# A change to a kernel

A Trainium2 kernel in raw Bass. Each change is traced through the code before it is run; then its result is given, and at the end why.

## The inputs

From the reference program:

~~~python
D_MODEL = 1024
BATCH = 1
SEQ = 256
DEPTH = 2
N_META = 16
RWKV_HEAD_DIM = 64
RWKV_WIDTH = D_MODEL // 4
RWKV_HEADS = RWKV_WIDTH // RWKV_HEAD_DIM
DECAY_LORA = 32
AAA_LORA = 32
GATE_LORA = 64
DIFF_QK_DIM = 64
DIFF_V_DIM = 2 * DIFF_QK_DIM
DIFF_WIDTH = D_MODEL // 2
DIFF_HEADS = DIFF_WIDTH // DIFF_V_DIM
CONV_WIDTH = D_MODEL - RWKV_WIDTH - DIFF_WIDTH
CONV_K = 3
ROPE_THETA = 500000.0
ROPE_DIM = DIFF_QK_DIM // 4
Q_BLOCK = 128
D_FF = 2816
N_EXPERTS = 8
TOP_K = 2
MOE_BLOCK = 256
N_DENSE = (DEPTH + 1) // 2
N_MOE = DEPTH // 2
NORM_EPS = 1e-6
RWKV_GN_EPS = 64e-5
SUBLN_EPS = 1e-5
NEG_INF = -1e30
RWKV_COLS = 3 * RWKV_WIDTH + DECAY_LORA + AAA_LORA + GATE_LORA
DIFF_COLS = 2 * DIFF_HEADS * 2 * DIFF_QK_DIM + DIFF_HEADS * DIFF_V_DIM
CONV_COLS = 3 * CONV_WIDTH
IN_COLS = RWKV_COLS + DIFF_COLS + CONV_COLS
kernel_name = "hymba_rwkv7_diffattn_shortconv_moe"
~~~

The reference program's inputs, by name, type and shape:

~~~text
x: float32 [1, 256, 1024]
meta_tokens: float32 [16, 1024]
mix_norm_g: float32 [2, 1024]
w_in: float32 [2, 1024, 3200]
tm_mu: float32 [2, 896]
tm_w0: float32 [2, 256]
tm_w_decay_up: float32 [2, 32, 256]
tm_a0: float32 [2, 256]
tm_w_a_up: float32 [2, 32, 256]
tm_w_g_up: float32 [2, 64, 256]
tm_k_k: float32 [2, 256]
tm_k_a: float32 [2, 256]
tm_r_k: float32 [2, 4, 64]
tm_gn_g: float32 [2, 256]
tm_gn_b: float32 [2, 256]
da_q_norm_g: float32 [2, 64]
da_k_norm_g: float32 [2, 64]
da_lambda_q1: float32 [2, 64]
da_lambda_k1: float32 [2, 64]
da_lambda_q2: float32 [2, 64]
da_lambda_k2: float32 [2, 64]
da_subln_g: float32 [2, 128]
sc_conv_w: float32 [2, 3, 256]
w_out: float32 [2, 1024, 1024]
ffn_norm_g: float32 [2, 1024]
ffn_w_gate: float32 [1, 1024, 2816]
ffn_w_up: float32 [1, 1024, 2816]
ffn_w_down: float32 [1, 2816, 1024]
router_w: float32 [1, 1024, 8]
moe_w_gate: float32 [1, 8, 1024, 2816]
moe_w_up: float32 [1, 8, 1024, 2816]
moe_w_down: float32 [1, 8, 2816, 1024]
~~~

## The kernel

This version passes the check below. Parts that the changes do not touch are left out, as marked.

~~~python
import math
from collections import namedtuple
from contextlib import ExitStack
import numpy as np
import concourse.bass as bass
from concourse import mybir
F32 = mybir.dt.float32
F32R = mybir.dt.float32r
I32 = mybir.dt.int32
U32 = mybir.dt.uint32
ALU = mybir.AluOpType
ACT = mybir.ActivationFunctionType
AXX = mybir.AxisListType.X
P = 128
D = 1024
DC = D // P
SEQ = 256
META = 16
T = SEQ + META
TILES = [(0, 128), (128, 128), (256, 16)]
OUT_TILES = [(META, 128), (META + 128, 128)]
NT = len(OUT_TILES)
# ... lines 23 to 26 left out
FF = 2816
FC = FF // P
NE = 8
TOPK = 2
IN_COLS = 3200
# ... lines 32 to 38 left out
CAP = 96
MAXO = (SEQ * TOPK) // CAP
NIT = NE + MAXO + 1
NFLAG = NE * (-(-SEQ // CAP) - 1)
SMALL_RING = 5
BIG_RING = 6
PARTS = 3
IN_PARTS = 2
SLOT = 2048
PIECE = 2 * P
# ... lines 49 to 55 left out
CONSTS = ["ident", "ones", "blk", "rope", "m16t", "m16", "moff", "m32s", "m32i", "causal", "tri"]
# ... lines 57 to 88 left out
def build(nc, A, out):
    ctx = ExitStack()
    with ctx:
        def sb(name, shape, dt=F32):
            return ctx.enter_context(nc.sbuf_tensor(name, shape, dt))
        def sems(*names):
            return namedtuple("Semaphores", names)(*(ctx.enter_context(nc.semaphore(n)) for n in names))
        ps = ctx.enter_context(nc.psum_tensor("ps", [P, 8, 512], F32))
        hT = sb("hT", [P, DC, T])
# ... lines 98 to 102 left out
        wide = CAP * -(-SEQ // CAP)
        cst = sb("cst", [P, P * len(CONSTS) + 3 * T + wide])
        C = namedtuple("Tables", CONSTS)(*(cst[:, P * k:P * k + P] for k in range(len(CONSTS))))
        o = P * len(CONSTS)
        cosT, sinT, resetT = (cst[:, o + k * T:o + (k + 1) * T] for k in range(3))
        iotaT = cst[:, o + 3 * T:o + 3 * T + wide]
        epsT = sb("epsT", [P, 3])
        msT = sb("msT", [P, 4 * T])
        rsT = sb("rsT", [P, 4 * T])
        small = sb("small", [P, 64])
# ... lines 113 to 133 left out
        sqT = carve(DC, T)
        used[0] = o_at = -(-used[0] // 8) * 8
        oT = carve(DC, T)
# ... lines 137 to 182 left out
        xm_hi, xm_lo = carve_parts("xm_hi", DC, CAP), carve_parts("xm_lo", DC, CAP)
# ... lines 184 to 189 left out
        oneh = carve(NT, CAP)
        gsel = carve(NT, 1)
        gslot = carve(1)
        lgS, sel, posx, gates, oh1, oh2, top8 = (carve(NT, NE) for _ in range(7))
# ... lines 194 to 197 left out
        tab = sb("tab", [1, 2, NIT], I32)
# ... lines 199 to 221 left out
        MIXN, FFNN = -(-IN_COLS // PIECE) + D // PIECE, 3 * FF // PIECE
        STATIC = 2 * MIXN + FFNN
        slot_of, prior, filled = [], [], [0] * BIG_RING
        last = [None] * BIG_RING
        load_value = []
# ... lines 227 to 239 left out
        per_item = [len(range(s, FFNN, BIG_RING)) for s in range(BIG_RING)]
        assert FFNN % PARTS == 0
        loaded = [ctx.enter_context(nc.semaphore(f"piece_in_slot{s}")) for s in range(BIG_RING)]
        S = sems(
            "consts_in", "params_act", "params_pool", "x_in", "lora_w_in", "out_stored", "router_in",
            "eps_set", "pads_zero", "vcol_mm", "vcol_ready", "vhalf_ready", "dve_chain", "pool_chain",
            "x_mm", "h_ready", "sq_ready", "nsum_mm", "root_ready", "kk_max", "rs_ready", "hn_ready",
            "proj_mm", "proj_act", "proj_dve",
            "shift_d", "hx_ready", "lora_act", "lora_sig", "lora_mm", "lora_out",
# ... lines 249 to 266 left out
        def freed(k):
            if MIXN <= k < MIXN + FFNN:
                return S.lo_ready, k - MIXN + 1
            l, q = (0, k) if k < MIXN else (1, k - MIXN - FFNN)
            n_in = -(-IN_COLS // PIECE)
# ... lines 272 to 287 left out
        def together(one, other):
            going = [one, other]
            while going:
                going = [g for g in going if next(g, "end") != "end"]
# ... lines 292 to 297 stand in the diff
                (A0, A["tm_a0"].rearrange("l (c p) -> (l c) p", p=P)),
                (KK, A["tm_k_k"].rearrange("l (c p) -> (l c) p", p=P)),
                (KA, A["tm_k_a"].rearrange("l (c p) -> (l c) p", p=P)),
                (RK, A["tm_r_k"].rearrange("l (c a) n -> (l c) (a n)", a=2)),
# ... lines 302 to 310 left out
        def _(sp):
# ... lines 312 to 319 left out
            for stage in (mixer_loads(0),
                          ffn_loads(A["ffn_w_gate"][0], A["ffn_w_up"][0], A["ffn_w_down"][0]),
                          mixer_loads(1)):
                for src, width in stage:
# ... lines 324 to 326 left out
                    if MIXN <= k < MIXN + FFNN and SMALL_RING <= s:
                        sp.wait_ge(S.h_ready, 2 * DC)
                    dst = slot(s)[:, 0:width].rearrange("p (c n) -> p c n", c=src.shape[1])
                    sp.dma_start(dst, src).then_inc(loaded[s], 16)
                    k += 1
            def item_loads(i, expert, first, end):
                pieces = list(ffn_loads(*(A[n][0, expert] for n in ("moe_w_gate", "moe_w_up", "moe_w_down"))))
                for j in range(first, end):
                    src = pieces[j][0]
                    if j != 2 * FFNN // 3:
                        after = item_prior[j + 1 if j + 1 == 2 * FFNN // 3 else j]
                        sp.wait_ge(S.lo_ready, i * FFNN + (FFNN + after + 1))
                    dst = slot(j % BIG_RING).rearrange("p (c n) -> p c n", c=src.shape[1])
                    sp.dma_start(dst, src).then_inc(loaded[j % BIG_RING], 16)
            sp.wait_ge(S.wout_mm, 2 * DC)
            item_loads(0, 0, 0, PARTS)
            with sp.Fori(0, NE - 1) as i:
                item_loads(i, i, PARTS, SMALL_RING)
                sp.wait_ge(S.h_ready, 4 * DC)
                item_loads(i, i, SMALL_RING, FFNN)
                item_loads(i + 1, i + 1, 0, PARTS)
            sp.wait_ge(S.table_ready, 1)
# ... lines 349 to 360 left out
        def _(pool):
# ... lines 362 to 370 left out
            for first, half, src in halves:
                row = DEPTH * first
                pool.dma_start(vrow[row:row + DEPTH, 64 * half:64 * half + 64], src).then_inc(S.params_pool, 16)
            for k, eps in enumerate((NORM_EPS, GN_EPS, SUB_EPS)):
                pool.memset(epsT[:, k:k + 1], eps).then_inc(S.eps_set, 1)
            for l in range(DEPTH):
                pool.wait_ge(S.h_ready, DC * (2 * l + 1))
# ... lines 378 to 381 left out
                pool.tensor_tensor(sqT[:, 0:7, :], prev(RWKV_CH, 1, 7), cur(RWKV_CH, 7),
                                   ALU.subtract).then_inc(S.shift_d, 1)
# ... lines 384 to 395 left out
                pool.tensor_tensor(oT[:, 6:8, :], oT[:, 6:8, :], cur(BG_CH, 2), ALU.mult).then_inc(S.oc_ready, 1)
                qk_cosine(l, 1)
        @block.scalar
        def _(act):
            for first, src in tall:
                row = DEPTH * first
# ... lines 402 to 405 left out
            def lambdas():
                act.wait_ge(S.lam_mm, 2)
                act.activation(small[:, 2:4], ps[:, 3, 0:2], ACT.Exp).then_inc(S.lam_exp, 1)
                act.activation(small[:, 4:6], ps[:, 4, 0:2], ACT.Exp).then_inc(S.lam_exp, 1)
            def squares(idx):
                for k in range(2):
                    act.wait_ge(S.h_ready, DC * idx + 4 * (k + 1))
                    act.activation(sqT[:, 4 * k:4 * k + 4, :], hT[:, 4 * k:4 * k + 4, :],
                                   ACT.Square).then_inc(S.sq_ready, 1)
            def inverse_root(dst, tmp, src, scale, eps, logged, done, k):
                bias = {} if eps is None else {"bias": epsT[:, eps:eps + 1]}
                act.activation(tmp, src, ACT.Ln, scale=scale, **bias).then_inc(logged, 1)
                act.wait_ge(logged, k)
                act.activation(dst, tmp, ACT.Exp, scale=-0.5).then_inc(done, 1)
            def chunked(x, n):
# ... lines 421 to 427 stand in the diff
                act.wait_ge(loaded[slot_of[k]], 16 * load_value[k])
                if q >= IN_PARTS:
                    act.wait_ge(S.proj_mm, NCH * l + 2 * (q - IN_PARTS) + 2)
                act.activation(wp_hi[:, q % IN_PARTS, 0:DC * n], slot(slot_of[k])[:, 0:DC * n],
# ... lines 432 to 509 left out
            def attention(l):
                def squares_gains(k):
                    act.activation(sqT[:, 4 * k:4 * k + 4, :], cur(Q_CH + 4 * k, 4), ACT.Square).then_inc(S.qk_sq, 1)
# ... lines 513 to 534 left out
                for u in range(14):
# ... lines 536 to 547 left out
                    if u >= 4 and u % 3 == 1:
                        h = u // 3 - 1
                        act.wait_ge(S.ob_mm, 4 * l + h + 1)
                        inverse_root(rsT[:, h * T:h * T + T], msT[:, h * T:h * T + T], ps[:, 3, 0:T], 1.0 / P, 2,
                                     S.ob_root, S.ob_inv, 4 * l + h + 1)
                    yield
            def output(l, h):
# ... lines 555 to 557 left out
                act.activation(sqT[:, h, :], oat[:, h, :], ACT.Square).then_inc(S.osq_ready, 1)
            def high(g, slot_no, value, parts):
                act.wait_ge(loaded[slot_no], value)
                if parts is not None:
                    act.wait_ge(S.parts_used, parts)
                act.activation(w_hi[:, g % PARTS, :], slot(slot_no), ACT.Copy).then_inc(S.hi_ready, 1)
# ... lines 564 to 569 stand in the diff
                    act.wait_ge(S.h_ready, DC * (2 * l + 1))
                squares(2 * l)
                in_high(l, 0)
                norm_root(2 * l)
# ... lines 574 to 584 left out
                for n in range(0, NCH, 2):
# ... lines 586 to 593 left out
                    if n == 16:
# ... lines 595 to 597 left out
                        inverse_root(rsT[:, 0:2 * T], msT[:, 0:2 * T], msT[:, 0:2 * T], 1.0, None, S.root_ready,
                                     S.rs_ready, NORMS * l + 2)
                together(rwkv(l), attention(l))
                squares(2 * l + 1)
                if l == 0:
# ... lines 603 to 609 left out
                    for j in range(FFNN):
# ... lines 611 to 617 left out
                        if j + PARTS < FFNN:
                            dense_high(j + PARTS)
                        if j % 2 and s < FC // 2:
                            act.wait_ge(S.hid_prod, s + 1)
                            act.activation(hd_hi[:, 2 * s:2 * s + 2, :], hmd[:, s % 2],
# ... lines 623 to 632 stand in the diff
                n = OUT_TILES[i][1]
                act.activation(hnTok[0:n, i, 0:512], ps[0:n, 2, :], ACT.Copy).then_inc(S.hntok_ready, 1)
                act.wait_ge(S.hntok_mm, k + 2)
# ... lines 636 to 642 stand in the diff
                    act.wait_ge(S.gather_mm, 2 * i + (half + 1))
                    act.activation(xm_hi[:, 4 * half:4 * half + 4, :],
                                   ps[:, 4 + half, 0:4 * CAP].rearrange("p (c t) -> p c t", c=4),
                                   ACT.Copy).then_inc(S.xm_hi_ready, 1)
            def slots_turned(i):
                act.wait_ge(S.oht_mm, i + 1)
                act.activation(ohT[0:CAP, :], ps[0:CAP, 6, 0:SEQ], ACT.Copy).then_inc(S.oht_ready, 1)
            gathered_high(0)
            slots_turned(0)
            act.wait_ge(S.table_ready, 1)
            n_items = act.value_load(ntab[0:1, 0:1], min_val=NE, max_val=NE + MAXO)
            act.preload_act_table(ACT.Silu)
            with act.Fori(0, n_items) as i:
                for j in range(FFNN):
                    s = j // 2
                    if j + PARTS < FFNN:
                        item_high(i, j + PARTS)
                    elif j < FFNN - 1:
                        item_high(i + 1, j + PARTS - FFNN)
                    if j % 2 and s < FC // 2:
                        act.wait_ge(S.parts_used, i * FFNN + (FFNN + j + 1))
# ... lines 664 to 672 left out
                act.wait_ge(S.parts_used, i * FFNN + 2 * FFNN)
                for z in range(2):
                    act.activation(y_hi[0:CAP, 512 * z:512 * z + 512], ps[0:CAP, 6 + z, :], ACT.Copy,
                                   scale=gslot[0:CAP, :]).then_inc(S.y_hi_ready, 1)
# ... lines 677 to 684 left out
        def _(dve):
# ... lines 686 to 692 left out
            def norm(idx, g):
                l = idx // 2
                dve.wait_ge(S.rs_ready, NORMS * l + (1 if idx % 2 == 0 else NORMS))
# ... lines 696 to 698 left out
            def in_low(l, q):
                k, n = (MIXN + FFNN) * l + q, min(PIECE, IN_COLS - PIECE * q)
                dve.wait_ge(S.wp_hi_ready, (NCH // 2 + 1) * l + q + 1)
                dve.tensor_tensor(wp_lo[:, q % IN_PARTS, 0:DC * n], slot(slot_of[k])[:, 0:DC * n],
                                  wp_hi[:, q % IN_PARTS, 0:DC * n], ALU.subtract).then_inc(S.wp_lo_ready, 1)
            def hx(l, c):
                dve.scalar_tensor_tensor(out=hxT[:, c, :], in0=sqT[:, c, :], scalar=vc(l, MU + c),
                                         in1=cur(c)[:, 0, :], op0=ALU.mult, op1=ALU.add).then_inc(S.hx_ready, 1)
            R, K, V = hxT[:, 0:2, :], hxT[:, 2:4, :], hxT[:, 4:6, :]
            def prep(l, n):
# ... lines 709 to 711 left out
                if n == 7:
# ... lines 713 to 715 left out
                    dve.tensor_scalar(lora[64:128, :], lora[64:128, :], 0.5, 0.5, ALU.mult,
                                      ALU.add).then_inc(S.lora_sig, 1)
# ... lines 718 to 744 left out
                if n == 17:
# ... lines 746 to 749 left out
                    dve.wait_ge(S.rs_ready, NORMS * l + 2)
# ... lines 751 to 776 left out
            def matrices(l, i):
# ... lines 778 to 780 left out
                def half(k):
# ... lines 782 to 793 left out
                dve.tensor_tensor(qm[0:n, :, 0:n], mt16[0:n, :, 0:n], bc(C.ident[0:n, 0:n], 4),
                                  ALU.add).then_inc(S.q1_ready, 1)
# ... lines 796 to 798 left out
                def add_to_q(need, have):
# ... lines 800 to 802 left out
                    dve.tensor_tensor(qm[0:n, :, 0:n], quad(6, n), qm[0:n, :, 0:n], ALU.add).then_inc(S.lvl_dve, 1)
# ... lines 804 to 833 left out
            def chain(l):
                dve.wait_ge(S.wt_act, 6 * l + 6)
                for c in range(NCHUNK):
# ... lines 837 to 854 left out
                    else:
                        step(dve.tensor_tensor(pst, stT[:, c], tail(PtT[:, :, CH * c + CH - 1], NR), ALU.mult))
                        dve.wait_ge(S.st_mm, 8 * l + c + 1)
                        dve.tensor_tensor(stT[:, c + 1], new, pst, ALU.add).then_inc(S.st_ready, 1)
                    dve.wait_ge(S.st_ready, 8 * l + c + 1)
                    yield
            def group_norm(l):
                dve.wait_ge(S.gn_mm, 2 * l + 1)
                dve.scalar_tensor_tensor(out=eT, in0=ps[:, 4:6, 0:T], scalar=-1.0 / NR, in1=eT, op0=ALU.mult,
                                         op1=ALU.add).then_inc(S.gn_cent, 1)
# ... lines 865 to 871 left out
                dve.tensor_tensor(oT[:, 0:2, :], eT, gT, ALU.mult).then_inc(S.oa_ready, 1)
                yield
            def qk_norm_rope(l, k):
# ... lines 875 to 882 left out
                dve.wait_ge(S.rs_ready, NORMS * l + 3 + k)
# ... lines 884 to 892 left out
            def softmax(l):
                def normalised(h):
                    at = slice(h * T, h * T + T)
                    dve.wait_ge(S.ob_inv, 4 * l + h + 1)
                    dve.scalar_tensor_tensor(out=oT[:, 2 + h, :], in0=oat[:, h, :], scalar=small[:, 8 + l:9 + l],
                                             in1=rsT[:, at], op0=ALU.mult, op1=ALU.mult).then_inc(S.ob_ready, 1)
# ... lines 899 to 906 left out
                def difference(u):
# ... lines 908 to 916 left out
                    dve.scalar_tensor_tensor(out=pd[0:n, b, 0:m], in0=prob[0:n, b, 0, 0:m], scalar=stat[0:n, b, 2:3],
                                             in1=scaled[0:n, 0:m], op0=ALU.mult,
                                             op1=ALU.subtract).then_inc(S.pd_ready, 1)
# ... lines 920 to 944 left out
            def low(g, slot_no):
                dve.tensor_tensor(w_lo[:, g % PARTS, :], slot(slot_no), w_hi[:, g % PARTS, :],
                                  ALU.subtract).then_inc(S.lo_ready, 1)
# ... lines 948 to 950 left out
            def item_low(i, j):
                dve.wait_ge(S.hi_ready, i * FFNN + (FFNN + j + 1))
                low(j, j % BIG_RING)
            for c in range(DC):
                dve.wait_ge(S.x_mm, c + 1)
                dve.tensor_copy(hT[:, c, :], ps[:, c % 2, 0:T]).then_inc(S.h_ready, 1)
# ... lines 957 to 960 left out
            for l in range(DEPTH):
# ... lines 962 to 964 left out
                dve.tensor_tensor(small[:, l:l + 1], vc(l, LAMQ), vc(l, LAMK), ALU.mult).then_inc(S.lam_prod, 1)
            def lambdas():
                dve.wait_ge(S.lam_exp, 2)
                step(dve.tensor_tensor(small[:, 6:8], small[:, 2:4], small[:, 4:6], ALU.subtract))
                for l in range(DEPTH):
                    step(dve.tensor_scalar(small[:, 6 + l:7 + l], small[:, 6 + l:7 + l], LAM_INIT[l], None, ALU.add))
            for l in range(DEPTH):
# ... lines 972 to 974 left out
                for c in range(DC):
                    dve.wait_ge(S.xp_hi_ready, DC * l + c + 1)
                    dve.tensor_tensor(xp_lo[:, c, :], hnT[:, c, :], xp_hi[:, c, :],
                                      ALU.subtract).then_inc(S.xp_lo_ready, 1)
# ... lines 979 to 983 left out
                    dve.tensor_copy(projT[:, n, 2:T + 2], ps[:, 1, 0:T]).then_inc(S.proj_dve, 1)
                    if n // 2 + IN_PARTS <= NCH // 2:
                        in_low(l, n // 2 + IN_PARTS)
                    prep(l, n)
# ... lines 988 to 994 stand in the diff
                if l == 0:
                    for c in range(DC):
                        dve.wait_ge(S.xd_hi_ready, c + 1)
                        dve.tensor_tensor(xd_lo[:, c, :], hnT[:, c, :], xd_hi[:, c, :],
                                          ALU.subtract).then_inc(S.xd_lo_ready, 1)
                    dense_low(1)
                    dense_low(2)
                    for j in range(FFNN):
# ... lines 1003 to 1008 left out
                        if j + PARTS < FFNN:
                            dense_low(j + PARTS)
                        if j % 2 and s < FC // 2:
                            dve.wait_ge(S.hd_hi_ready, s + 1)
                            dve.tensor_tensor(hd_lo[:, 2 * s:2 * s + 2, :], hmd[:, s % 2], hd_hi[:, 2 * s:2 * s + 2, :],
                                              ALU.subtract).then_inc(S.hd_lo_ready, 1)
                    for c in range(DC):
                        if c < DC - 1:
                            dve.wait_ge(S.down_mm, c + 1)
# ... lines 1018 to 1023 stand in the diff
                step(dve.max(top8[:, i, :], lgS[:, i, :]))
                step(dve.max_index(idx8[:, i, :], top8[:, i, :], lgS[:, i, :]))
            dve.tensor_tensor(gw[:, :, 1], top8[:, :, 1], top8[:, :, 0], ALU.subtract).then_inc(S.gap_ready, 1)
            step(dve.tensor_copy(fidx, idx8[:, :, 0:2]))
            for j, oh in ((0, oh1), (1, oh2)):
                step(dve.tensor_tensor(oh, bc(iotaT[:, 0:NE], NT), tail(fidx[:, :, j], NE), ALU.is_equal))
            dve.tensor_tensor(sel, oh1, oh2, ALU.add).then_inc(S.sel_ready, 1)
            dve.wait_ge(S.gap_exp, 1)
            step(dve.tensor_scalar(gw[:, :, 0], gw[:, :, 1], 1.0, None, ALU.add))
            step(dve.reciprocal(gw[:, :, 0], gw[:, :, 0]))
            step(dve.tensor_tensor(gw[:, :, 1], gw[:, :, 1], gw[:, :, 0], ALU.mult))
            for j, oh in ((0, oh1), (1, oh2)):
                step(dve.tensor_tensor(oh, oh, tail(gw[:, :, j], NE), ALU.mult))
            step(dve.tensor_tensor(gates, oh1, oh2, ALU.add))
            dve.wait_ge(S.pos_mm, 1)
# ... lines 1039 to 1045 stand in the diff
                step(dve.tensor_copy(ev[0:1, NE * r:NE * r + NE], iotaT[0:1, 0:NE]))
                step(dve.memset(ov[0:1, NE * r:NE * r + NE], float(CAP * (r + 1))))
            step(dve.tensor_tensor_scan(incl[0:1, :], C.ones[0:1, 0:NFLAG], flag[0:1, :], 0.0, ALU.mult, ALU.add))
            step(dve.memset(fsum[:], 0.0))
            step(dve.tensor_scalar(fsum[0:1, 1, NIT - 1:NIT], incl[0:1, NFLAG - 1:NFLAG], float(NE), None, ALU.add))
# ... lines 1051 to 1053 left out
            step(dve.tensor_tensor(eqg[0:1], bc(incl[0:1, :], MAXO), tail(iotaT[0:1, 1:1 + MAXO], NFLAG), ALU.is_equal))
            step(dve.tensor_copy(fsum[0:1, 0, 0:NE], iotaT[0:1, 0:NE]))
            for row, values in ((0, ev), (1, ov)):
                step(dve.tensor_tensor(pick[0:1], eqg[0:1], bc(values[0:1, :], MAXO), ALU.mult))
# ... lines 1058 to 1086 stand in the diff
                    s = j // 2
                    if j + PARTS < FFNN:
                        item_low(i, j + PARTS)
                    elif j + PARTS == FFNN:
                        item_low(i + 1, 0)
                    if j == FC + 2:
                        one_hot(i + 1)
                    if j % 2 and s < FC // 2:
                        dve.wait_ge(S.msilu_ready, i * (FC // 2) + (s + 1))
                        dve.tensor_tensor(hmTok[0:CAP, s % 2, :], ps[0:CAP, 2 + s % 2, 0:PIECE], sgm[0:CAP, s % 2, :],
                                          ALU.mult).then_inc(S.mhid_prod, 1)
                    if j % 2 and 1 <= s <= FC // 2:
                        dve.wait_ge(S.hm_hi_ready, i * (FC // 2) + s)
                        dve.tensor_tensor(hm_lo[:, 2 * s - 2:2 * s, :],
                                          ps[:, 4 + (s - 1) % 2, 0:2 * CAP].rearrange("p (c t) -> p c t", c=2),
                                          hm_hi[:, 2 * s - 2:2 * s, :], ALU.subtract).then_inc(S.hm_lo_ready, 1)
                for z in range(2):
                    dve.wait_ge(S.y_hi_ready, 2 * i + (z + 1))
                    dve.scalar_tensor_tensor(out=y_lo[0:CAP, 512 * z:512 * z + 512], in0=ps[0:CAP, 6 + z, :],
                                             scalar=gslot[0:CAP, :], in1=y_hi[0:CAP, 512 * z:512 * z + 512],
                                             op0=ALU.mult, op1=ALU.subtract).then_inc(S.y_lo_ready, 1)
                item_low(i + 1, 1)
                gathered_low(i + 1)
                for c in range(DC):
                    dve.wait_ge(S.scat_mm, DC * i + (c + 1))
                    dve.tensor_tensor(hT[:, c, META:T], ps[:, c % 4, 0:SEQ], hT[:, c, META:T],
                                      ALU.add).then_inc(S.h_item, 1)
                slot_gates(i + 1)
                item_low(i + 1, 2)
            for i, (t0, n) in enumerate(OUT_TILES):
# ... lines 1117 to 1119 left out
        def _(pe):
            mm = pe.matmul
            def group(out, pairs, start=True, stop=True, **kw):
                pairs = list(pairs)
                for k, (a, b) in enumerate(pairs):
                    ins = mm(out, a, b, start=start and k == 0, stop=stop and k == len(pairs) - 1, **kw)
                return ins
            def piece_view(k, n):
                return slot(slot_of[k])[:, 0:DC * n].rearrange("p (c n) -> p c n", c=DC)
            def norm_sum(idx):
# ... lines 1130 to 1136 stand in the diff
                width = min(PIECE, IN_COLS - PIECE * q)
                w = [x[:, q % IN_PARTS, 0:DC * width].rearrange("p (c n) -> p c n", c=DC) for x in (wp_hi, wp_lo)]
                if n % 2 == 0:
                    pe.wait_ge(S.wp_lo_ready, (NCH // 2 + 1) * l + q + 1)
# ... lines 1141 to 1150 left out
            def rwkv_lora(l):
# ... lines 1152 to 1154 left out
                for k, (a, b) in enumerate(((0, 32), (32, 64), (64, 128))):
                    for p in range(2):
                        ins = mm(ps[:, 2 + 2 * k + p, 0:T], lora_w[a:b, P * p:P * p + P], lora[a:b, :],
# ... lines 1158 to 1178 left out
            def matrices(l, i):
# ... lines 1180 to 1192 left out
                def half(k):
# ... lines 1194 to 1264 left out
            def chain(l):
                pe.wait_ge(S.wt_act, 6 * l + 6)
                for c in range(NCHUNK):
# ... lines 1268 to 1278 left out
                    for h in range(4):
                        p, q = h // 2, 64 * (h % 2)
                        mm(ps[q:q + 64, 6, 64 * p:64 * p + 64], tokBK[r:r + n, i, 1, 64 * h:64 * h + 64],
                           tokAV[r:r + n, i, 1, 64 * h:64 * h + 64], start=p == 0, stop=False, skip_group_check=True)
                    pe.wait_ge(S.u_ready, NCHUNK * l + c + 1)
                    for h in range(4):
                        p, q = h // 2, 64 * (h % 2)
                        ins = mm(ps[q:q + 64, 6, 64 * p:64 * p + 64], tokBK[r:r + n, i, 0, 64 * h:64 * h + 64],
                                 uTok[r:r + n, i, 64 * h:64 * h + 64], start=False, stop=True, skip_group_check=True)
                    ins.then_inc(S.st_mm, 1)
                    yield
            def outputs(l):
                pe.wait_ge(S.u_ready, NCHUNK * (l + 1))
                for h in range(4):
                    p, q = h // 2, 64 * (h % 2)
                    for i, (t0, n) in enumerate(TILES):
                        mm(ps[q:q + 64, 4 + h, t0:t0 + n], tokAV[0:n, i, 1, 64 * h:64 * h + 64], rkm[i][0:n, h, 0:n],
                           start=i == 0, stop=False, skip_group_check=True)
                        mm(ps[q:q + 64, 4 + h, t0:t0 + n], uTok[0:n, i, 64 * h:64 * h + 64], rbm[i][0:n, h, 0:n],
                           start=False, stop=False, skip_group_check=True)
                    for c in range(1, NCHUNK):
                        t0, n = CH * c, min(CH, T - CH * c)
                        ins = mm(ps[q:q + 64, 4 + h, t0:t0 + n], stT[q:q + 64, c, p, :], RtT[q:q + 64, p, t0:t0 + n],
                                 start=False, stop=True, skip_group_check=True)
# ... lines 1303 to 1314 stand in the diff
                yield
                for i in range(3):
                    yield from matrices(l, i)
                yield from chain(l)
                yield from outputs(l)
            def attention(l):
                yield
                for i, (t0, n) in enumerate(TILES):
                    for h in range(4):
                        ins = pe.transpose(ps[0:n, i, P * h:P * h + P], cur(V_CH + h)[:, 0, t0:t0 + n], C.ident)
                    ins.then_inc(S.vt_mm, 1)
                yield
                for k in range(2):
# ... lines 1328 to 1332 left out
                    head_sums(0, sqT[:, 4 * k:4 * k + 4, :], S.qk_mm)
                    yield
                    pe.wait_ge(S.qg_ready, 8 * l + 4 * k + 4)
                    pe.wait_ge(S.root_ready, NORMS * l + 3 + k)
# ... lines 1337 to 1354 left out
                def turn(u):
# ... lines 1356 to 1360 left out
                    for k in range(i + 1):
                        k0, kn = TILES[k]
                        ins = pe.transpose(ps[0:kn, 2, P * k:P * k + n], pd[0:n, u % 2, k0:k0 + kn], C.ident[0:n, 0:n])
                    ins.then_inc(S.pt_mm, 1)
                def values(h):
# ... lines 1366 to 1368 left out
                    for k, (k0, kn) in enumerate(TILES):
                        ins = mm(ps[:, 3, k0:T], vTok[0:kn, k, P * h:P * h + P], pT[0:kn, k, k0:T],
                                 start=k == 0, stop=k == 2, skip_group_check=True)
                    ins.then_inc(S.o_mm, 1)
                pe.wait_ge(S.qk_ready, 2 * l + 2)
                for u in range(14):
# ... lines 1375 to 1379 left out
                    if 1 <= u < 13:
                        turn(u - 1)
                    if u >= 4 and u % 3 == 1:
                        h = u // 3 - 1
# ... lines 1384 to 1402 stand in the diff
                for k, (a, b) in enumerate(pairs):
                    ins = mm(out, lhs[a], rhs[b], start=first and k == 0, stop=last and k == 2)
                return ins
            def weights(j, width):
                return [w[:, j % PARTS, :].rearrange("p (c n) -> p c n", n=width) for w in (w_hi, w_lo)]
            pe.wait_ge(S.consts_in, 16)
            pe.wait_ge(S.x_in, 64)
            for c in range(DC):
                if c >= 2:
                    pe.wait_ge(S.h_ready, c - 1)
                for i, (t0, n) in enumerate(TILES):
                    ins = pe.transpose(ps[:, c % 2, t0:t0 + n], xTok[0:n, i, P * c:P * c + P], C.ident[0:n, 0:n])
# ... lines 1415 to 1419 left out
            pe.transpose(ps[:, 2, 0:nr], vrow[0:nr, :], C.ident[0:nr, 0:nr]).then_inc(S.vcol_mm, 1)
            pe.wait_ge(S.lam_prod, DEPTH)
            mm(ps[:, 3, 0:DEPTH], C.ones[0:64, :], small[0:64, 0:DEPTH], start=True, stop=True).then_inc(S.lam_mm, 1)
            mm(ps[:, 4, 0:DEPTH], C.ones[64:P, :], small[64:P, 0:DEPTH], start=True, stop=True).then_inc(S.lam_mm, 1)
# ... lines 1424 to 1479 left out
            for i, (t0, n) in enumerate(OUT_TILES):
                ins = group(ps[0:n, 0, NE * i:NE * i + NE], ((hnT[:, c, t0:t0 + n], router[:, c, :])
                                                             for c in range(DC)))
            ins.then_inc(S.lg_mm, 1)
            for k in range(2 * NT):
                i, half = k // 2, k % 2
                t0, n = OUT_TILES[i]
                if k >= 2:
                    pe.wait_ge(S.hntok_ready, k - 1)
                for c in range(4):
                    ins = pe.transpose(ps[0:n, 2 + half, P * c:P * c + P], hnT[:, 4 * half + c, t0:t0 + n], C.ident)
                ins.then_inc(S.hntok_mm, 1)
            pe.wait_ge(S.sel_ready, 1)
            for i, (t0, n) in enumerate(OUT_TILES):
                group(ps[0:n, 1, NE * i:NE * i + NE],
                      [(C.ones[:, 0:n], sel[:, j, :]) for j in range(i)] + [(C.tri[0:n, 0:n], sel[0:n, i, :])])
# ... lines 1496 to 1502 stand in the diff
                    ins = group(ps[:, 4 + c // 4, CAP * (c % 4):CAP * (c % 4) + CAP],
                                ((hnTok[0:n, i, P * c:P * c + P], oneh[0:n, i, :])
                                 for i, (t0, n) in enumerate(OUT_TILES)))
                    if c % 4 == 3:
                        ins.then_inc(S.gather_mm, 1)
            def turn_slots():
                for i, (t0, n) in enumerate(OUT_TILES):
                    ins = pe.transpose(ps[0:CAP, 6, t0 - META:t0 - META + n], oneh[0:n, i, :], C.ident[0:n, 0:n])
                ins.then_inc(S.oht_mm, 1)
                group(ps[0:CAP, 7, 0:1], ((oneh[0:n, i, :], gsel[0:n, i, :]) for i, (t0, n) in enumerate(OUT_TILES))
# ... lines 1513 to 1518 stand in the diff
                for j in range(FFNN):
                    pe.wait_ge(S.lo_ready, it * FFNN + (FFNN + j + 1))
                    s, z = j // 2, j % 2
                    if j < 2 * pairs:
                        w = weights(j, PIECE)
                        if z == 0 and s >= 2:
                            pe.wait_ge(S.mhid_prod, it * pairs + (s - 1))
                        if s < 2:
                            pe.wait_ge(S.h_item, it * DC + (5, 7, 7, 8)[j])
                        for c in range(DC):
                            if j == 0 and c % 4 == 0:
                                pe.wait_ge(S.xm_lo_ready, 2 * it + (c // 4 + 1))
                            ins = split_products(ps[0:CAP, 2 * z + s % 2, 0:PIECE], [x[:, c, :] for x in (xm_hi, xm_lo)],
                                                 [x[:, c, :] for x in w], c == 0, c == DC - 1)
                    else:
                        w = weights(j, D)
                        if j == 2 * pairs:
                            pe.wait_ge(S.oht_ready, it + 1)
                            pe.wait_ge(S.gslot_ready, it + 1)
# ... lines 1538 to 1554 left out
                for c in range(DC):
# ... lines 1556 to 1559 left out
                    if c >= 4:
                        pe.wait_ge(S.h_item, DC * it + (DC + c - 3))
# ... lines 1562 to 1565 left out
            pe.wait_ge(S.h_item, n_items * DC + DC)
# ... lines 1567 to 1586 left out
~~~

## The check

Each version is built for the chip and then run in the instruction-level simulator with its race detector on. The run must end, and the outputs must be finite and agree with the reference within bounds. A version can fail by a data race, a semaphore race, a deadlock, NaN or inf, wrong values, a read of memory that it has not written, or a refusal by the build. The simulator fills memory that was never written with NaN and refuses most reads of bytes that still belong to an earlier tile.

## Change 1, to the kernel above

~~~diff
--- before.py
+++ after.py
@@ -292,6 +292,7 @@
         LVM, LVA, LVD = (11, 8), (6, 5), (5, 3)
         HALVES = 6
         NORMS = 5
+        NORM_BANK = (7, 0, 0, 0)
         tall = [(MIXG, A["mix_norm_g"].rearrange("l (c p) -> (l c) p", p=P)),
                 (MU, A["tm_mu"].rearrange("l (c p) -> (l c) p", p=P)),
                 (W0, A["tm_w0"].rearrange("l (c p) -> (l c) p", p=P)),
@@ -421,7 +422,7 @@
                 return x[:, 0:n * T].rearrange("p (c t) -> p c t", c=n)
             def norm_root(idx):
                 act.wait_ge(S.nsum_mm, idx + 1)
-                inverse_root(rsT[:, 0:T], msT[:, 0:T], ps[:, 7, 0:T], 1.0 / D, 0, S.root_ready, S.rs_ready,
+                inverse_root(rsT[:, 0:T], msT[:, 0:T], ps[:, NORM_BANK[idx], 0:T], 1.0 / D, 0, S.root_ready, S.rs_ready,
                              NORMS * (idx // 2) + (1 if idx % 2 == 0 else NORMS))
             def in_high(l, q):
                 k, n = (MIXN + FFNN) * l + q, min(PIECE, IN_COLS - PIECE * q)
@@ -564,6 +565,10 @@
             def dense_high(j):
                 k = MIXN + j
                 high(j, slot_of[k], 16 * load_value[k], j - PARTS + 1 if j >= PARTS else None)
+            def item_high(i, j):
+                q = j % BIG_RING
+                high(j, q, i * (16 * per_item[q]) + 16 * (filled[q] + j // BIG_RING + 1),
+                     i * FFNN + (FFNN + j - PARTS + 1))
             for l in range(DEPTH):
                 log_exp_table()
                 if l:
@@ -623,10 +628,7 @@
                                            ACT.Copy).then_inc(S.hd_hi_ready, 1)
                 else:
                     norm_root(3)
-            def item_high(i, j):
-                q = j % BIG_RING
-                high(j, q, i * (16 * per_item[q]) + 16 * (filled[q] + j // BIG_RING + 1),
-                     i * FFNN + (FFNN + j - PARTS + 1))
+                    item_high(0, 0)
             for k in range(0, 2 * NT, 2):
                 act.wait_ge(S.hntok_mm, k + 1)
                 i = k // 2
@@ -636,7 +638,7 @@
                 act.activation(hnTok[0:n, i, 512:1024], ps[0:n, 3, :], ACT.Copy).then_inc(S.hntok_ready, 1)
             act.wait_ge(S.gap_ready, 1)
             act.activation(gw[:, :, 1], gw[:, :, 1], ACT.Exp).then_inc(S.gap_exp, 1)
-            for j in range(PARTS):
+            for j in range(1, PARTS):
                 item_high(0, j)
             def gathered_high(i):
                 for half in range(2):
@@ -988,7 +990,7 @@
                 together(rwkv(l), attention(l))
                 for c in range(DC):
                     dve.wait_ge(S.wout_mm, DC * l + c + 1)
-                    dve.tensor_tensor(hT[:, c, :], ps[:, c % 2, 0:T], hT[:, c, :], ALU.add).then_inc(S.h_ready, 1)
+                    dve.tensor_tensor(hT[:, c, :], ps[:, c, 0:T], hT[:, c, :], ALU.add).then_inc(S.h_ready, 1)
                 if l == 0:
                     dense_low(0)
                 norm(2 * l + 1, FFNG)
@@ -1018,6 +1020,7 @@
                         else:
                             dve.wait_ge(S.parts_used, FFNN)
                         dve.tensor_tensor(hT[:, c, :], ps[:, c, 0:T], hT[:, c, :], ALU.add).then_inc(S.h_ready, 1)
+            item_low(0, 0)
             dve.wait_ge(S.lg_mm, 1)
             step(dve.tensor_copy(lgS, ps[:, 0, 0:NT * NE].rearrange("p (i e) -> p i e", e=NE)))
             for i in range(NT):
@@ -1039,7 +1042,33 @@
             step(dve.tensor_copy(posx, ps[:, 1, 0:NT * NE].rearrange("p (i e) -> p i e", e=NE)))
             step(dve.scalar_tensor_tensor(out=posx, in0=posx, scalar=1.0, in1=sel, op0=ALU.add, op1=ALU.mult))
             step(dve.tensor_scalar(posx, posx, -1.0, None, ALU.add))
+            def one_hot(k):
+                if k is None:
+                    e, first = 0, 0
+                else:
+                    e = dve.value_load(tab[0:1, 0, bass.ds(k, 1)], min_val=0, max_val=NE - 1)
+                    first = dve.value_load(tab[0:1, 1, bass.ds(k, 1)], min_val=0, max_val=wide - CAP)
+                for i, (t0, n) in enumerate(OUT_TILES):
+                    dve.tensor_scalar(oneh[0:n, i, :], iotaT[0:n, bass.ds(first, CAP)], posx[0:n, i, bass.ds(e, 1)],
+                                      None, ALU.is_equal)
+                dve.tensor_copy(gsel, gates[:, :, bass.ds(e, 1)]).then_inc(S.oneh_ready, 1)
+            def gathered_low(i):
+                for half in range(2):
+                    dve.wait_ge(S.xm_hi_ready, 2 * i + (half + 1))
+                    dve.tensor_tensor(xm_lo[:, 4 * half:4 * half + 4, :],
+                                      ps[:, 4 + half, 0:4 * CAP].rearrange("p (c t) -> p c t", c=4),
+                                      xm_hi[:, 4 * half:4 * half + 4, :], ALU.subtract).then_inc(S.xm_lo_ready, 1)
+            def slot_gates(i):
+                dve.wait_ge(S.gslot_mm, i + 1)
+                dve.tensor_copy(gslot[0:CAP, :], ps[0:CAP, 7, 0:1]).then_inc(S.gslot_ready, 1)
+            assert PARTS == 3
             step(dve.tensor_copy(cnt[0:1, 0:NE], ps[0:1, 1, NT * NE:(NT + 1) * NE]))
+            one_hot(None)
+            dve.tensor_copy(small[:, 10:11], small[:, 9:10]).then_inc(S.h_item, DC)
+            gathered_low(0)
+            for j in range(1, PARTS):
+                item_low(0, j)
+            slot_gates(0)
             for r in range(NFLAG // NE):
                 step(dve.tensor_scalar(flag[0:1, NE * r:NE * r + NE], cnt[0:1, 0:NE], float(CAP * (r + 1)), None,
                                        ALU.is_gt))
@@ -1058,29 +1087,6 @@
                 step(dve.tensor_reduce(fsum[0:1, row, NE:NE + MAXO], pick[0:1], AXX, ALU.add))
             dve.tensor_copy(tab[:], fsum[:]).then_inc(S.table_ready, 1)
             dve.wait_ge(S.table_ready, 1)
-            def one_hot(k):
-                e = dve.value_load(tab[0:1, 0, bass.ds(k, 1)], min_val=0, max_val=NE - 1)
-                first = dve.value_load(tab[0:1, 1, bass.ds(k, 1)], min_val=0, max_val=wide - CAP)
-                for i, (t0, n) in enumerate(OUT_TILES):
-                    dve.tensor_scalar(oneh[0:n, i, :], iotaT[0:n, bass.ds(first, CAP)], posx[0:n, i, bass.ds(e, 1)],
-                                      None, ALU.is_equal)
-                dve.tensor_copy(gsel, gates[:, :, bass.ds(e, 1)]).then_inc(S.oneh_ready, 1)
-            def gathered_low(i):
-                for half in range(2):
-                    dve.wait_ge(S.xm_hi_ready, 2 * i + (half + 1))
-                    dve.tensor_tensor(xm_lo[:, 4 * half:4 * half + 4, :],
-                                      ps[:, 4 + half, 0:4 * CAP].rearrange("p (c t) -> p c t", c=4),
-                                      xm_hi[:, 4 * half:4 * half + 4, :], ALU.subtract).then_inc(S.xm_lo_ready, 1)
-            def slot_gates(i):
-                dve.wait_ge(S.gslot_mm, i + 1)
-                dve.tensor_copy(gslot[0:CAP, :], ps[0:CAP, 7, 0:1]).then_inc(S.gslot_ready, 1)
-            assert PARTS == 3
-            one_hot(0)
-            dve.tensor_copy(small[:, 10:11], small[:, 9:10]).then_inc(S.h_item, DC)
-            for j in range(PARTS):
-                item_low(0, j)
-            gathered_low(0)
-            slot_gates(0)
             n_items = dve.value_load(ntab[0:1, 0:1], min_val=NE, max_val=NE + MAXO)
             with dve.Fori(0, n_items) as i:
                 for j in range(FFNN):
@@ -1130,7 +1136,7 @@
                 for c in range(DC):
                     if c % 4 == 0:
                         pe.wait_ge(S.sq_ready, 2 * idx + c // 4 + 1)
-                    ins = mm(ps[:, 7, 0:T], C.ones, sqT[:, c, :], start=c == 0, stop=c == DC - 1)
+                    ins = mm(ps[:, NORM_BANK[idx], 0:T], C.ones, sqT[:, c, :], start=c == 0, stop=c == DC - 1)
                 ins.then_inc(S.nsum_mm, 1)
             def project(l, n):
                 q = n // 2
@@ -1303,12 +1309,16 @@
                     if h == 3:
                         ins.then_inc(S.y_mm, 1)
                     yield
+                project_early(l, 0)
                 pe.wait_ge(S.y_sb, 2 * l + 2)
                 head_sums(4, eT, S.gn_mm)
+                project_early(l, 1)
                 yield
                 pe.wait_ge(S.gn_sq, l + 1)
                 head_sums(6, cumT, S.gn_mm)
-                yield
+                project_early(l, 2)
+                yield
+                project_early(l, 3)
                 yield
             def rwkv(l):
                 token_rows(l)
@@ -1384,19 +1394,29 @@
                         pe.wait_ge(S.osq_ready, 4 * l + h + 1)
                         mm(ps[:, 3, 0:T], C.ones, sqT[:, h, :], start=True, stop=True).then_inc(S.ob_mm, 1)
                     yield
+            EARLY = 4
+            def w_out_chunk(l, d):
+                k = (MIXN + FFNN) * l + -(-IN_COLS // PIECE) + d // 2
+                if d % 2 == 0:
+                    pe.wait_ge(loaded[slot_of[k]], 16 * load_value[k])
+                return piece_view(k, PIECE)[:, :, P * (d % 2):P * (d % 2) + P]
+            def project_early(l, d):
+                if d == 0:
+                    pe.wait_ge(S.oc_ready, l + 1)
+                    pe.wait_ge(S.ob_ready, 4 * l + 4)
+                w = w_out_chunk(l, d)
+                group(ps[:, d, 0:T], ((w[:, c, :], oT[:, c, :]) for c in range(2, DC)), stop=False,
+                      skip_group_check=True)
             def project_out(l):
                 pe.wait_ge(S.oa_ready, l + 1)
-                pe.wait_ge(S.oc_ready, l + 1)
-                pe.wait_ge(S.ob_ready, 4 * l + 4)
                 for d in range(DC):
-                    k = (MIXN + FFNN) * l + -(-IN_COLS // PIECE) + d // 2
-                    w = piece_view(k, PIECE)
-                    if d % 2 == 0:
-                        pe.wait_ge(loaded[slot_of[k]], 16 * load_value[k])
-                    if d >= 2:
-                        pe.wait_ge(S.h_ready, DC * (2 * l + 1) + d - 1)
-                    ins = group(ps[:, d % 2, 0:T], ((w[:, c, P * (d % 2):P * (d % 2) + P], oT[:, c, :])
-                                                    for c in range(DC)))
+                    if d < EARLY:
+                        k = (MIXN + FFNN) * l + -(-IN_COLS // PIECE) + d // 2
+                        w = piece_view(k, PIECE)[:, :, P * (d % 2):P * (d % 2) + P]
+                    else:
+                        w = w_out_chunk(l, d)
+                    ins = group(ps[:, d, 0:T], ((w[:, c, :], oT[:, c, :]) for c in range(2 if d < EARLY else DC)),
+                                start=d >= EARLY, skip_group_check=True)
                     ins.then_inc(S.wout_mm, 1)
             def split_products(out, lhs, rhs, first, last, swap=False):
                 pairs = ((0, 0), (0, 1), (1, 0))
@@ -1496,7 +1516,6 @@
             group(ps[0:1, 1, NT * NE:(NT + 1) * NE], [(C.ones[0:n, 0:1], sel[0:n, i, :]) for i, (t0, n) in enumerate(OUT_TILES)]
                   ).then_inc(S.pos_mm, 1)
             pe.wait_ge(S.hntok_ready, 2 * NT)
-            pe.wait_ge(S.table_ready, 1)
             def gather(i):
                 pe.wait_ge(S.oneh_ready, i + 1)
                 for c in range(DC):
@@ -1513,6 +1532,7 @@
                       ).then_inc(S.gslot_mm, 1)
             gather(0)
             turn_slots()
+            pe.wait_ge(S.table_ready, 1)
             n_items = pe.value_load(ntab[0:1, 0:1], min_val=NE, max_val=NE + MAXO)
             with pe.Fori(0, n_items) as it:
                 pairs = FC // 2
~~~

### Trace

1. Inventory, in diff order.
- `NORM_BANK = (7, 0, 0, 0)`; `norm_root` on ACT reads that bank.
- ACT: `item_high` is defined earlier, `item_high(0, 0)` follows `norm_root(3)`, and the later loop is `range(1, PARTS)`.
- DVE: the mixer residual reads `ps[:, c]`, all 8 banks; `item_low(0, 0)` precedes the `lg_mm` wait.
- DVE: `one_hot(None)`, the `h_item` increment, `gathered_low(0)`, `item_low` 1 and 2, and `slot_gates(0)` move before the table arithmetic.
- PE: `norm_sum` bank; `project_early(l, 0..3)` inside `outputs`; `project_out` over banks 0..7 without the `h_ready` wait; the `table_ready` wait moves after `turn_slots()`.

2. Norm banks. For idx 1, PE writes bank 0 after `sq_ready` 3. `squares(1)` waits `h_ready` 8+4=12, so DVE has finished reading bank 0 (c=0, count 9). For idx 2, `h_ready` 20 follows the dense residual's c=0 read at 17. For idx 3, 28 follows 25. All three start after the bank's last reader.

3. Next writers of bank 0. After idx 2, `project` needs `xp_lo_ready`, which comes from hnT, which needs `rs_ready`, which follows ACT's Ln read. After idx 3 the router products read hnT, with the same dependence on `rs_ready`. After idx 1 the dense products need `xd_lo_ready`, again downstream. The wait lines on PE before the router are left out, but they existed for hnT and are not edited.

4. Accumulation in banks 0..3. `project_early` opens bank d with start on c=2 and ends with `stop=False`. `project_out` for d<4 adds c=0,1 with `start=d >= EARLY`, False. A start in between would clear the bits over the bank, as the Trainium skill's PSUM page says. Between them PE issues `head_sums(4, ...)`, `head_sums(6, ...)` and the other early chunks. Those go to banks from 4 upward and to separate banks d. The sum is c=2..7 plus c=0..1, all eight terms. For d=4..7 start is True at c=0 and the range is DC: also eight.

5. Who still reads banks 0..3 when `project_early(l, 0)` starts? It waits `ob_ready` 4l+4. `normalised(3)` gives the last increment after `ob_inv` 4l+4. That follows ACT's Ln of bank 3, the square of `oat`, and the value product of head 3, which used every probability tile. Scores and transposes in banks 0..2 were therefore consumed. The concurrent rwkv generator uses bank 6 and `4 + h` in the printed lines. Its left-out lines ran beside attention's banks 0..3 already, which gives no printed sign of a read there.

6. Operands of the early product. oT[2:6] is covered by `ob_ready`, oT[6:8] by Pool's `oc_ready` l+1. oT[0:2] is not read early; DVE writes it later and `project_out` waits `oa_ready`. Weights: d=0 and d=2 wait `loaded[slot_of[k]]`, and d=1,3 use the same pieces. `project_out` rereads them with no wait, later on the same engine. Is the slot refilled in between? Reuse of a W_out piece hangs on completion of its last product, and no `wout_mm` increment is issued until `project_out`. `freed` is partly left out, so its exact value is not visible.

7. Banks 4..7 in `project_out`. DVE reads banks 4:6 in `gn_cent`; the variance in 6..7 is consumed before `eT` times `gT` yields `oa_ready`. PE waits `oa_ready` before d=4. The y values were taken by `y_sb` 2l+2. The removed wait protected the two-bank rotation; with eight banks, each is written once, and DVE reads after `wout_mm` 8l+c+1.

8. Deadlock question: PE now waits `ob_ready` 4l+4 inside the rwkv generator, while `together` alternates it with attention. Every attention product must be issued before that wait. PE attention has yields before and after the V transposes, three per k, then two in each of 14 turns: near 36. The rwkv side has one yield, three `matrices`, chain NCHUNK=9 (272 tokens, chunk 32), then 4 from `outputs`: 14 plus three times the yields of `matrices`. With eight or more per call the wait comes at 38 or later. `matrices` has six halves plus inversion levels, so that is likely, but its yields are left out.

9. The same question on DVE: `group_norm` waits `gn_mm` 2l+1, which PE now issues only after `ob_ready` 4l+4. `normalised(3)` must therefore stand earlier in DVE's order. The chain's nine yields plus three `matrices` compare with about 28 softmax yields. Eight or more yields per `matrices` again suffice. ACT's u=13 `inverse_root` must likewise precede its wait on `gn_cent`; same count. No printed line places these in the bad order; it remains the largest uncertainty.

10. `item_high(0, 0)`. It waits `loaded[0]` at 16*(filled[0]+1) and `parts_used` 33+0-3+1=31. Dense part 30 was the last user of w_hi[0] (30%3=0), so 31 protects it. SP loads item piece 0 after `wout_mm` 16, which PE passed before norm_sum(3). `hi_ready` becomes 34, and DVE's `item_low(0, 0)` waits 33+0+1=34. That makes `lo_ready` 34, the value PE wants for j=0. The dense phase held w_hi beside hnT, so the early write does not touch hnT. Mixer scratch is dead by `h_ready` 32, which `norm_root(3)` implies.

11. `one_hot(None)`. Was the old content the same? The table gives expert iota 0 and offset 0 from the `memset` of fsum, so e=0, first=0. posx, gates and cnt each end in a `step` before it. `bass.ds(0, CAP)` with plain integers describes a static slice; in the loop `one_hot(i + 1)` still loads registers after `table_ready`.

12. Cycle check of the MoE head. DVE gives `oneh_ready` 1. PE, past `hntok_ready` 4, gathers into banks 4,5 and turns slots in 6,7. ACT does `item_high` 1,2 (`parts_used` 32, 33, dense only), then `gathered_high(0)`. DVE `gathered_low(0)` waits `xm_hi_ready` 1,2, then `item_low` 1,2 wait `hi_ready` 35, 36. `slot_gates(0)` waits `gslot_mm` 1. DVE then builds the table; PE waits `table_ready` afterwards. None of the earlier work needs the table.

13. Early `h_item` 8. At it=0 PE writes banks 0..3. Bank 0 was read by lgS, bank 1 by posx and cnt, all closed by `step` before the increment. Banks 2,3 are covered by `hntok_ready` 4. The table code reads only SBUF. Could oneh or xm_lo alias flag, incl, pick or eqg? oneh is carved before the lgS group; part of the layout (lines 184 to 189 and 194 to 197) is left out, so this is not settled, though the visible carving is sequential.

14. Weighing. Values, bits and counts close. The riskiest new access is the early write of banks 0..3 beside the rwkv tail; `pe.wait_ge(S.ob_ready, 4 * l + 4)` closes it. The remaining risks are the generator order of steps 8 and 9 and the scratch aliasing of step 13, neither shown faulty. The forecast is that the version will pass.

Verdict before the run: it passes the check (chance of passing: 77 in 100).

### Result

The version passed the check.

## Why change 1 passed

A near version failed with a data race:

~~~text
PsumBankConflict: PSUM bank conflict (core 0): DVE READ(ps) and the earlier PE WRITE(ps) both use PSUM bank 7, partitions 0-31, and nothing orders them: the earlier instruction is PE instruction #1218 and engine DVE is only synchronized with PE instructions through #1217.
Prior Instruction I-5034 :  PE Matmult wait:S[sq_ready]>=3 out=[dt.float32@ps_set+3584:[[4096, 128], [1, 272]]] in=[dt.float32@arena_set+6850:[[33216, 128], [1, 272]], dt.float32@cst_set+128:[[2512, 128], [1, 128]]] start_tensor_calc=True stop_tensor_calc=False tile_size=(128, 128) tile_position=(0, 0) 
[cut]
~~~

From that version to this one:

~~~diff
--- before.py
+++ after.py
@@ -293,4 +293,5 @@
         HALVES = 6
         NORMS = 5
+        NORM_BANK = (7, 0, 0, 0)
         tall = [(MIXG, A["mix_norm_g"].rearrange("l (c p) -> (l c) p", p=P)),
                 (MU, A["tm_mu"].rearrange("l (c p) -> (l c) p", p=P)),
@@ -422,5 +423,5 @@
             def norm_root(idx):
                 act.wait_ge(S.nsum_mm, idx + 1)
-                inverse_root(rsT[:, 0:T], msT[:, 0:T], ps[:, 7, 0:T], 1.0 / D, 0, S.root_ready, S.rs_ready,
+                inverse_root(rsT[:, 0:T], msT[:, 0:T], ps[:, NORM_BANK[idx], 0:T], 1.0 / D, 0, S.root_ready, S.rs_ready,
                              NORMS * (idx // 2) + (1 if idx % 2 == 0 else NORMS))
             def in_high(l, q):
@@ -1136,5 +1137,5 @@
                     if c % 4 == 0:
                         pe.wait_ge(S.sq_ready, 2 * idx + c // 4 + 1)
-                    ins = mm(ps[:, 7, 0:T], C.ones, sqT[:, c, :], start=c == 0, stop=c == DC - 1)
+                    ins = mm(ps[:, NORM_BANK[idx], 0:T], C.ones, sqT[:, c, :], start=c == 0, stop=c == DC - 1)
                 ins.then_inc(S.nsum_mm, 1)
             def project(l, n):
~~~

The easiest place to break is the norm sum behind the mixer residual. The residual now reads `ps[:, c, 0:T]`, so its last read, c = 7, is of bank 7. `squares(1)` waits `DC * idx + 4 * (k + 1)`, which is `h_ready` 12 for its first half. PE may therefore start `norm_sum(1)` at `sq_ready` 3, when only residual chunks 0 to 3 are known to be done.

In the near version that product wrote bank 7. Its message shows exactly this: a PE Matmult waiting `S[sq_ready]>=3`, with `start_tensor_calc=True`, and a DVE read of bank 7 synchronized with PE only through #1217, while the product is #1218. The DVE read is likely the c = 7 residual.

`NORM_BANK = (7, 0, 0, 0)` moves the sum to bank 0, whose residual read raises `h_ready` to 9, already implied by 12. For idx 3 the numbers are 25 and 28. `norm_root` reads the same table entry, so reader and writer agree. Before the change bank 7 was safe here because the mixer residual used only `ps[:, c % 2, 0:T]`.

The deciding rule is the message's: two engines on one PSUM bank and the same partitions need an order. The Trainium skill's page "PSUM — Partial Sum Buffer" likewise asks for semaphores by bank and quadrant.

The trace in hindsight. Step 2 decided it, with the right counts: `h_ready` 12 against 9 for idx 1, and 28 against 25 for idx 3. It never says what bank 7 would have met, and step 14 names a different line as the riskiest.

Step 7 is false where it says "with eight banks, each is written once". Banks 0 to 3 are written twice per layer, by `project_early` with `stop=False` and then by `project_out` with `start=d >= EARLY`. Step 4 has this right.

Steps 8 and 9 rested on the left-out yields of `matrices` and on estimated turn counts; the pass settles that this generator order does not deadlock. Step 6 left the end of `freed` open and step 13 the scratch layout; the run reported no fault from either. Chip behaviour is not run.

To carry over. When a residual is spread over more PSUM banks, check each product that starts on a partial count of that residual, and confirm that the count already covers the last read of the bank it writes.
